# A change to a kernel

A Trainium2 kernel in Tile for eight cores. Each change is traced through the code before it is run; then its result is given, and at the end why.

## The inputs

From the reference program:

~~~python
D_MODEL = 1024
BATCH = 1
SEQ = 1024
DEPTH = 1
N_BRANCH = 4
MIX = D_MODEL // 4
ML_HEADS = 4
ML_DH = MIX // ML_HEADS
ML_CHUNK = 64
GLA_HEADS = 4
GLA_DH = MIX // GLA_HEADS
GLA_RANK = 16
GLA_TAU = 16.0
GLA_CHUNK = 16
CONF_WIDTH = 31
SC_WIDTH = 3
FFN_WIDTH = 3
FFN_HIDDEN = ((8 * D_MODEL // 3 + 255) // 256) * 256
EPS = 1e-6
IN_SPLITS = (
    ("ml_q", MIX), ("ml_k", MIX), ("ml_v", MIX), ("ml_o", MIX),
    ("ml_i", ML_HEADS), ("ml_f", ML_HEADS),
    ("gla_q", MIX), ("gla_k", MIX), ("gla_v", MIX), ("gla_r", MIX), ("gla_a", GLA_RANK),
    ("conf", 2 * MIX),
    ("sc", 3 * MIX),
    ("gate", N_BRANCH * D_MODEL),
)
IN_WIDTH = sum(w for _, w in IN_SPLITS)
kernel_name = "hybrid_gated_mlstm_gla_conformer_shortconv_block"
_drawn_inputs = setup_float32
def setup_float32(seed: int = 0) -> dict:
    key = jax.random.key(0)
    keys = list(jax.random.split(key, 40))
    def nrm(shape, scale):
        return jax.random.normal(keys.pop(), shape, jnp.float32) * scale
    L = DEPTH
    D = D_MODEL
    return {
        "x": nrm((BATCH, SEQ, D), 1.0),
        "c": nrm((BATCH, D), 1.0),
        "ada_w": nrm((L, D, 6 * D), 0.5 * D ** -0.5),
        "ada_b": nrm((L, 6 * D), 0.02),
        "tm_pre_g": 1.0 + nrm((L, D), 0.05),
        "tm_post_g": 1.0 + nrm((L, D), 0.05),
        "cm_pre_g": 1.0 + nrm((L, D), 0.05),
        "cm_post_g": 1.0 + nrm((L, D), 0.05),
        "w_in": nrm((L, D, IN_WIDTH), D ** -0.5),
        "ml_i_bias": nrm((L, ML_HEADS), 0.1),
        "ml_f_bias": 3.0 + nrm((L, ML_HEADS), 0.5),
        "ml_norm_g": 1.0 + nrm((L, MIX), 0.05),
        "w_ml_out": nrm((L, MIX, D), MIX ** -0.5),
        "gla_w_a2": nrm((L, GLA_RANK, MIX), GLA_RANK ** -0.5),
        "gla_a_bias": nrm((L, MIX), 0.1),
        "gla_norm_g": 1.0 + nrm((L, MIX), 0.05),
        "w_gla_out": nrm((L, MIX, D), MIX ** -0.5),
        "conf_dw_w": nrm((L, CONF_WIDTH, MIX), CONF_WIDTH ** -0.5),
        "conf_dw_b": nrm((L, MIX), 0.02),
        "conf_ln_g": 1.0 + nrm((L, MIX), 0.05),
        "conf_ln_b": nrm((L, MIX), 0.02),
        "w_conf_out": nrm((L, MIX, D), MIX ** -0.5),
        "conf_out_b": nrm((L, D), 0.02),
        "sc_dw_w": nrm((L, SC_WIDTH, MIX), SC_WIDTH ** -0.5),
        "w_sc_out": nrm((L, MIX, D), MIX ** -0.5),
        "merge_gate_b": nrm((L, N_BRANCH * D), 0.02),
        "w_o": nrm((L, D, D), D ** -0.5),
        "ffn_w_up": nrm((L, D, 2 * FFN_HIDDEN), D ** -0.5),
        "ffn_dw_w": nrm((L, FFN_WIDTH, 2 * FFN_HIDDEN), FFN_WIDTH ** -0.5),
        "ffn_w_down": nrm((L, FFN_HIDDEN, D), FFN_HIDDEN ** -0.5),
    }
def setup_float32(seed=0):
    import zlib
    import numpy as np
    out = dict(_drawn_inputs(seed))
    spreads = {}
    factors = {'tm_post_g': 3.828,
     'cm_pre_g': 2.903,
     'cm_post_g': 3.894,
     'ml_i_bias': 64.0,
     'ml_norm_g': 8.0,
     'gla_a_bias': 8.0,
     'gla_norm_g': 8.0,
     'conf_dw_b': 8.0,
     'conf_ln_g': 8.0,
     'conf_ln_b': 40.845,
     'conf_out_b': 29.215,
     'merge_gate_b': 8.0}
    for name, (base, spread) in spreads.items():
        noise = np.random.default_rng([zlib.crc32(name.encode()), seed]).standard_normal(out[name].shape)
        drawn = base * np.exp(spread * noise) if base else spread * noise
        out[name] = __import__('jax').numpy.asarray(drawn.astype(out[name].dtype))
    for name, factor in factors.items():
        out[name] = (out[name] * factor).astype(out[name].dtype)
    return out
def setup_inputs():
    return {k: jnp.asarray(v).astype(jnp.bfloat16) for k, v in setup_float32(0).items()}
~~~

## The kernel

This version passes the check below. Parts that the changes do not touch are left out, as marked.

~~~python
import numpy as np
import ml_dtypes
import concourse.bass as bass
import concourse.tile as tile
from concourse import mybir
from concourse import replica_groups as rgm
from concourse.libnrt import PhysicalAddress
BF = mybir.dt.bfloat16
F = mybir.dt.float32
I16 = mybir.dt.int16
A = mybir.ActivationFunctionType
O = mybir.AluOpType
X = mybir.AxisListType.X
ds = bass.ds
G8 = [list(range(8))]
EPS = 1e-6
NEG = -1e30
HW = 352
def input_shard_spec():
    return {
        "x": (None, ("core_a", "core_b", "hbm"), None),
        "c": (None, ("core_a", "core_b", "hbm")),
        "ada_w": (None, ("core_a", "core_b", "hbm"), None),
    }
# ... lines 25 to 45 left out
def kernel(tc, ins, outs):
    nc = tc.nc
    V, S, P, T = nc.vector, nc.scalar, nc.gpsimd, nc.tensor
# ... lines 49 to 54 left out
    with tc.sbuf_pool(name="sb", bufs=1) as sb, tc.psum_pool(name="ps", bufs=1) as ps:
        def psum(shape, dt, tag, bufs, name):
            return ps.tile(shape, dt, tag=tag, bufs=bufs, name=name)
        def mm(shape, name, dt=F):
            return psum(shape, dt, "mm", 4, name)
        def sm(shape, name, dt=F):
            return psum(shape, dt, "sm", 4, name)
        def t_(shape, dt, name, **k):
            return sb.tile(shape, dt, name=name, **k)
        live = []
        cap_now = [3.3]
        def ld(out, in_, cost=0.0, q=None, cap=None):
            cap = cap or cap_now[0]
            d = (q or nc.sync).dma_start(out=out, in_=in_)
            if cost:
                tot = 0.0
                for prev, c_ in reversed(live):
                    tot += c_
                    if tot >= cap:
                        tc.add_manual_dep(d.ins, prev.ins.name,
                                          mybir.DependencyInfo(mybir.DependencyClass.Sync, mybir.DependencyReason.DATA),
                                          reason="bounded DMA backlog")
                        break
                live.append((d, cost))
            return d
        def v128(name):
            return ins[name][0, :].rearrange("(r c) -> r c", c=128)
# ... lines 82 to 88 left out
        wg = [t_([128, 8, 128], BF, f"wg{b}") for b in range(4)]
        x_own = t_([128, 1024], BF, "x_own")
# ... lines 91 to 110 left out
        cob = t_([128, 1024], BF, "cob")
        ada_r = t_([128, 4096], BF, "ada_r", tag="w_up_s")
        ident, ones, negm = cb[:, 0, :], cb[:, 1, :], cb[:, 2, :]
        ndexp, ones4, d4 = cf[:, 0:512], cf[:, 512:640], cf[:, 640:644]
        oneh, ngm, nj0 = co[:, 0:8], co[:, 8:16], co[:, 16:24]
        def load_w1(j, cap=None):
            for k in (0, 4):
                ld(w1[j][:, k:k + 4], w_in[:, k:k + 4, ds(offs[j], 128)], 0.75, cap=cap)
        def load_wg(b):
            for k in (0, 4):
                ld(wg[b][:, k:k + 4], w_in[:, k:k + 4, ds(pid * 128 + 3352 + 1024 * b, 128)], 0.75)
        def row(r0, n, src, q=None):
            ld(R3[r0:r0 + n, :], src, q=q)
        ld(R1[0:6, :], ins["sc_dw_w"][0, :, :].rearrange("k (r c) -> (k r) c", c=128))
# ... lines 125 to 137 left out
        for r0, nm in ((34, "gla_norm_g"), (40, "conf_ln_g"), (42, "conf_ln_b")):
            row(r0, 2, v128(nm), q=P)
        on1 = t_([128, 128], F, "on1")
        epsh = t_([128, 8], F, "epsh")
# ... lines 142 to 156 left out
        keep = tc.keep_in_program_order
        keep(S.preload_act_table_set("natural_log_exp_and_others"))
        def a2a(dst, src, pat="R p S f -> S p R f"):
            with tc.collective(replica_groups=G8, shared_outs=[dst], sems=1) as cc:
                inc = cc.remote_dma_broadcast_einops(dst, src, remote_sem=cc.sems[0], rearrange=pat)
                cc.wait_inc(cc.sems[0], inc, acquire=[dst])
        def ag(dst, src):
            with tc.collective(replica_groups=G8, shared_outs=[dst], sems=1) as cc:
                inc = cc.remote_dma_broadcast_einops(dst, src, remote_sem=cc.sems[0], repeat="R p f -> S p R f")
                cc.wait_inc(cc.sems[0], inc, acquire=[dst])
        ET = mybir.EngineType
        with tc.manual_schedule(engines={ET.PE, ET.Activation, ET.DVE, ET.Pool}):
# ... lines 169 to 192 left out
            def mod_mm(w, n, name):
                pm = sm([128, 32], "pm" + name)
                for i in range(n):
                    T.matmul(pm[:, i:i + 1], w[:, 128 * i:128 * i + 128], cs[:], start=True, stop=True)
                mine = t_([128, n], F, "mm" + name)
                V.tensor_copy(mine[:], pm[:, 0:n])
                ev = t_([128, 8, n], F, "me" + name)
                res = t_([128, n], F, "mr" + name)
                def fin(bias):
                    V.tensor_reduce(out=res[:], in_=ev[:].rearrange("p r i -> p i r"), axis=X, op=O.add)
                    V.tensor_tensor(out=res[:], in0=res[:], in1=bias, op=O.add)
                return res, ev, mine, fin
            px = [mm([128, 4, 128], "px", BF) for _ in range(2)]
            def px_tr(i):
                for k in range(4):
                    T.transpose(px[i][:, k, :], xs[:, 512 * i + 128 * k:512 * i + 128 * k + 128], ident)
# ... lines 209 to 212 left out
            def to_cols(R, n, name):
                v = t_([128, n], F, name)
                pv = sm([128, n], "pv", BF)
                T.transpose(pv[:], R[0:n, :], ident[0:n, 0:n])
                V.tensor_copy(v[:], pv[:])
                return v
# ... lines 219 to 225 left out
            with tc.collective(replica_groups=G8, shared_outs=[ev_t[:]] + dsts, sems=5) as cc:
                incs = [cc.remote_dma_broadcast_einops(ev_t[:], mine_t[:], remote_sem=cc.sems[4], repeat="R p f -> S p R f")]
                for c in range(4):
# ... lines 229 to 234 left out
                    incs.append(cc.remote_dma_broadcast_einops(dsts[c], src, remote_sem=cc.sems[c], repeat="R p f -> S p R f"))
                cc.wait_inc(cc.sems[4], incs[0], acquire=[ev_t[:]])
                for c in range(4):
                    cc.wait_inc(cc.sems[c], incs[c + 1], acquire=[dsts[c]])
            row(38, 2, v128("conf_dw_b"))
            row(32, 2, v128("ml_norm_g"))
# ... lines 241 to 278 left out
            def diag(eng, i0):
                eng.tensor_tensor(out=dg[:, i0:i0 + 4, :], in0=ident.unsqueeze(1).to_broadcast([128, 4, 128]),
                                  in1=cw[:, i0:i0 + 4].unsqueeze(2).to_broadcast([128, 4, 128]), op=O.mult)
            for i0 in range(0, 28, 4):
                diag(P, i0)
            def modulate(k):
                o = hT[:, k // 2, :, k % 2, :]
                V.tensor_scalar(out=o, in0=o, scalar1=G1[:, k:k + 1], scalar2=SH1[:, k:k + 1], op0=O.mult, op1=O.add)
# ... lines 287 to 311 left out
            def load_dn(j, tag):
                r0, r1 = ((0, 128), (128, 256), (256, 352))[j]
                w = t_([128, 8, 1024], BF, f"w_dn{j}", tag=tag)
                for s4 in range(8):
                    ld(w[0:r1 - r0, s4], dn_d[r0:r1, s4, :], 0.8)
                w_dn.append(w)
            def proj(w, h, name, k0=0, k1=8, p_=None):
                p_ = p_ or mm([128, 512], name)
                for kt in range(k0, k1):
                    T.matmul(toks(p_), w[:, kt, :], hT[:, kt // 2, 4 * h:4 * h + 4, kt % 2, :], start=kt == 0, stop=kt == 7)
                return p_
            def toks(p_):
                return p_[:].rearrange("p (s t) -> p s t", s=4)
            gs = [t_([128, 8, 128], BF, f"gs{i}") for i in range(4)]
            gr = [t_([128, 8, 128], BF, f"gr{i}") for i in range(4)]
            def gate(b, h):
                return proj(wg[b], h, "p2")
            def gate_fin(b, h, p2):
                S.activation(gs[b][:, 4 * h:4 * h + 4, :], toks(p2), A.Tanh, scale=0.5, bias=hv[:, b:b + 1])
            def a2a_many(pairs):
                with tc.collective(replica_groups=G8, shared_outs=[d[:] for d, _, _ in pairs], sems=len(pairs)) as cc:
                    incs = []
                    for i, (d, s_, kind) in enumerate(pairs):
                        kw = {"rearrange": "R p S f -> S p R f"} if kind else {"repeat": "R p f -> S p R f"}
                        incs.append(cc.remote_dma_broadcast_einops(d[:], s_[:], remote_sem=cc.sems[i], **kw))
                    for i, (d, _, _) in enumerate(pairs):
                        cc.wait_inc(cc.sems[i], incs[i], acquire=[d[:]])
            prow = sm([128, 128], "prow")
            for kt in range(8):
# ... lines 341 to 349 left out
            pAB = [mm([128, 512], "p1") for _ in range(4)]
            def ab_step(k0, k1, js=(0, 1)):
                for kt in range(k0, k1):
                    if 0 in js and kt in (2, 3):
                        modulate(kt)
                    for i in [2 * j + h for j in js for h in range(2)]:
                        proj(w1[i // 2], i % 2, "p1", kt, kt + 1, pAB[i])
# ... lines 357 to 422 left out
            def decay(i):
                n = 32 * (i + 1)
                V.tensor_tensor(out=D3[:, :, o3[i]:o3[i] + n], in0=bg[:, :, n - 1:n].to_broadcast([128, 2, n]), in1=bg[:, :, 0:n], op=O.subtract)
# ... lines 426 to 432 left out
            PW = t_([128, 4, 128], BF, "PW")
# ... lines 434 to 470 left out
            pg_ = payb[:, 130:258].rearrange("p (a e) -> p a e", a=2)
            S.activation(sC[:, 4:8, 32:160], toks(p21), A.Copy)
            S.activation(sC[:, 5:8, 0:32], toks(p21)[:, 0:3, 96:128], A.Copy)
            p30 = proj(wg[3], 0, "p2", 0, 4)
            pSt = sm([128, 2, 130], "pSt")
            for a in range(2):
                T.matmul(pSt[:, a, :], ktm[:, 128 * a:128 * a + 128], vw[:, 2 * a:2 * a + 2, :], start=True, stop=True)
            V.tensor_copy(pm_[0:64], pSt[0:64, :, 0:65])
            V.tensor_copy(pm_[64:128], pSt[64:128, :, 65:130])
# ... lines 480 to 482 left out
            for a in range(2):
                T.transpose(pTg[:, 2 + a, :], kB[:, a, 192:320], ident)
            kdt = t_([128, 2, 128], BF, "kdt")
            V.tensor_copy(kdt[:], pTg[:, 2:4, :])
            V.tensor_copy(vtg[:], pTg[:, 0:2, :].rearrange("p a c -> p (a c)"))
            proj(wg[3], 0, "p2", 4, 8, p30)
            pSg = sm([128, 2, 128], "pSg")
            for a in range(2):
                T.matmul(pSg[:, a, :], kdt[:, a, :], vtg[:, 128 * a:128 * a + 128], start=True, stop=True)
            V.tensor_copy(pg_[0:64], pSg[0:64, :, 0:64])
            S.activation(pg_[64:128], pSg[64:128, :, 64:128], A.Copy)
            st = t_([128, 8, 140], F, "st", tag="la")
            a2a_many([(rC, sC, 1), (st, pay, 0)])
# ... lines 496 to 509 left out
            for g in range(2):
                for k in range(0, 8, 2):
                    ld(w_up[:, k:k + 2, g, :], up_d[:, k:k + 2, ds(pid * HW + 2816 * g, HW)], 0.55)
            gate_fin(3, 0, p30)
            gate_fin(3, 1, p31)
            V.tensor_scalar(out=qzg[0:64, :, 0, :], in0=rB[0:64, 0:2, :], scalar1=0.125, scalar2=None, op0=O.mult)
            V.tensor_scalar(out=qzg[64:128, :, 1, :], in0=rB[64:128, 0:2, :], scalar1=0.125, scalar2=None, op0=O.mult)
            a2a_many([(gr[3], gs[3], 1), (ev_r, mine_r, 0)])
            pQ = sm([128, 2, 2, 128], "pQ")
            for a in range(2):
                T.matmul(pQ[:, a], rA[:, 2 + a, :], qzm[:, a], start=True, stop=True)
            pS2 = sm([128, 8], "pS2")
            T.matmul(pS2[:, 0:4], bl, d4, start=True, stop=True)
            T.matmul(pS2[:, 4:8], ml_, d4, start=True, stop=True)
            colv = t_([128, 8], F, "colv")
# ... lines 525 to 571 left out
            GM = t_([128, 10, 8], F, "GM")
# ... lines 573 to 581 left out
            L = t_([128, 6, 8], F, "Lw")
# ... lines 583 to 603 left out
            def prods(eng, c0, n, w_, j0, j1):
                nj = j1 - j0
                eng.tensor_tensor(out=prod[:, j0:j1, c0:c0 + 2 * n].rearrange("p j (a e) -> p j a e", a=2),
                                  in0=stb[:, j0:j1, c0:c0 + 2 * n].rearrange("p j (a e) -> p j a e", a=2),
                                  in1=w_[:, :, j0:j1].rearrange("p a j -> p j a").unsqueeze(3).to_broadcast([128, nj, 2, n]), op=O.mult)
# ... lines 609 to 621 left out
            def conv(i):
                for k in range(31):
                    T.matmul(pc[:, i, :], dg[:, 6 + 2 * k + i, :], cu[:, i, 2 + k:130 + k], start=k == 0, stop=k == 30)
# ... lines 625 to 635 left out
            V.tensor_tensor(out=Gc[:], in0=mod_r[:, 24:32], in1=v1[:, 24:32], op=O.mult)
            us = t_([128, 2, 128], BF, "us")
            V.tensor_tensor(out=us[:], in0=psc[:], in1=scbg[:], op=O.mult)
            V.tensor_tensor(out=hx[:, 0], in0=nI[:], in1=ex3[:, 0].unsqueeze(2).to_broadcast([128, 4, 65]), op=O.mult)
            p21 = gate(2, 1)
            gate_fin(2, 1, p21)
            pC = sm([128, 258], "pC")
            for j in range(8):
                T.matmul(pC[:], ident, prod[:, j, :], start=j == 0, stop=j == 7)
            Cst = t_([128, 258], BF, "Cst")
            S.activation(Cst[:], pC[:], A.Copy)
            for i in range(2):
                S.activation(cd[:, i, :], pc[:, i, :], A.Identity, bias=v1[:, 38 + i:39 + i])
            load_dn(0, "bigD")
            mg = [t_([128, 8, 128], BF, f"mg{b}", tag=("mg0", "mg1", "gs2", "gs3")[b]) for b in range(4)]
            tsl = [slice(0, 64), slice(64, 128)]
            def branch(b, w, u):
                pys = []
                for hh in range(2):
                    py = mm([128, 4, 128], "py")
                    for k4 in range(4):
                        kt = 4 * hh + k4
                        for i in range(2):
                            T.matmul(py[:, k4, :], w[:, i, 128 * kt:128 * kt + 128], u[:, i, :], start=i == 0,
                                     stop=(i == 1 and b != 2))
                        if b == 2:
                            T.matmul(py[:, k4, :], cob[:, 128 * kt:128 * kt + 128], ones, start=False, stop=True)
                    pys.append(py)
                return pys
            def gated(b, pys, hh, t=slice(0, 128)):
                hs = slice(4 * hh, 4 * hh + 4)
                V.scalar_tensor_tensor(out=mg[b][:, hs, t], in0=gr[b][:, hs, t], scalar=1.0, in1=pys[hh][:, :, t], op0=O.add, op1=O.mult)
            p10 = gate(1, 0)
            pX = sm([128, 4, 65], "pX")
            for h in range(4):
                a, b = h // 2, h % 2
                T.matmul(pX[:, h, :], qzm[:, a, b, :], Cst[:, 65 * a:65 * a + 65], start=True, stop=True)
            pO = sm([128, 4, 64], "pO")
            for h in range(4):
# ... lines 675 to 680 left out
            H = t_([128, 8, 64], F, "H")
            hq = t_([128, 8, 64], F, "hq")
            den = t_([128, 2, 4], F, "den")
            hss = t_([128, 2, 8], F, "hss")
            hs2 = t_([128, 8], F, "hs2")
            Hn = t_([128, 8, 64], BF, "Hn")
            uT = t_([128, 4, 128], BF, "uT")
            S.activation(H[:, 4:8], pO[:], A.Copy)
            gate_fin(1, 0, p10)
            S.activation(hq[:, 4:8], pO[:], A.Square)
            bst = t_([128, 6], F, "bst")
            bag = t_([128, 4], F, "bag")
            V.tensor_tensor(out=hx[:, 1], in0=pX[:], in1=ex3[:, 1].unsqueeze(2).to_broadcast([128, 4, 65]), op=O.mult)
            V.bn_stats(bst[:], pct[:].rearrange("p a c -> p (a c)"))
            V.bn_aggr(bag[:, 0:2], bst[:])
            V.tensor_tensor(out=hx[:, 0], in0=hx[:, 0], in1=hx[:, 1], op=O.add)
            V.tensor_scalar(out=bag[:, 2:3], in0=bag[:, 1:2], scalar1=EPS, scalar2=None, op0=O.add)
            P.tensor_tensor(out=bag[:, 3:4], in0=bag[:, 2:3], in1=epsh[:, 0:1], op=O.pow)
            dn = hx[:, 0, :, 64:65].rearrange("p h o -> p (h o)")
            V.scalar_tensor_tensor(out=den[:, 0], in0=dn, scalar=-1.0, in1=dn, op0=O.mult, op1=O.max)
            V.tensor_tensor(out=den[:, 0], in0=den[:, 0], in1=ex3[:, 2], op=O.max)
            V.reciprocal(den[:, 1], den[:, 0])
            V.tensor_tensor(out=H[:, 0:4], in0=hx[:, 0, :, 0:64], in1=den[:, 1].unsqueeze(2).to_broadcast([128, 4, 64]), op=O.mult)
            S.activation(hq[:, 0:4], H[:, 0:4], A.Square)
            cn = t_([128, 256], BF, "cn")
            V.tensor_scalar(out=cn[:], in0=pct[:].rearrange("p a c -> p (a c)"), scalar1=bag[:, 0:1], scalar2=bag[:, 3:4],
                            op0=O.subtract, op1=O.mult)
            V.tensor_reduce(out=hss[:, 0, 4:8], in_=hq[:, 4:8], axis=X, op=O.add)
            V.tensor_scalar(out=hs2[:, 4:8], in0=hss[:, 0, 4:8], scalar1=1.0 / 64, scalar2=EPS, op0=O.mult, op1=O.add)
            V.tensor_reduce(out=hss[:, 0, 0:4], in_=hq[:, 0:4], axis=X, op=O.add)
            V.tensor_scalar(out=hs2[:, 0:4], in0=hss[:, 0, 0:4], scalar1=1.0 / 64, scalar2=EPS, op0=O.mult, op1=O.add)
            P.tensor_tensor(out=hss[:, 1], in0=hs2[:], in1=epsh[:], op=O.pow)
            V.tensor_tensor(out=Hn[:], in0=H[:], in1=hss[:, 1].unsqueeze(2).to_broadcast([128, 8, 64]), op=O.mult)
            V.tensor_tensor(out=og[:, 2:4], in0=og[:, 2:4], in1=rB[:, 6:8, :], op=O.mult)
            p11 = gate(1, 1)
            gate_fin(1, 1, p11)
            p00 = gate(0, 0)
            pcn = sm([128, 2, 128], "pcn", BF)
            for i in range(2):
                T.transpose(pcn[:, i, :], cn[:, 128 * i:128 * i + 128], ident)
            cv = t_([128, 2, 128], F, "cv")
            for i in range(2):
                S.activation(cv[:, i, :], pcn[:, i, :], A.Identity, scale=hv[:, 8 + i:9 + i], bias=hv[:, 10 + i:11 + i])
            ct2 = t_([128, 2, 128], F, "ct2")
            S.activation(ct2[:], cv[:], A.Tanh)
            gate_fin(0, 0, p00)
            uc = t_([128, 2, 128], BF, "uc")
            V.scalar_tensor_tensor(out=uc[:], in0=ct2[:], scalar=1.0, in1=cv[:], op0=O.add, op1=O.mult)
            p01 = gate(0, 1)
            gate_fin(0, 1, p01)
            with tc.collective(replica_groups=G8, shared_outs=[gr[b][:] for b in (2, 1, 0)], sems=3) as cc:
                incs = []
                for i, b in enumerate((2, 1, 0)):
                    incs.append(cc.remote_dma_broadcast_einops(gr[b][:], gs[b][:], remote_sem=cc.sems[i], rearrange="R p S f -> S p R f"))
                for i, b in enumerate((2, 1, 0)):
                    cc.wait_inc(cc.sems[i], incs[i], acquire=[gr[b][:]])
            pu = sm([128, 4, 128], "pu", BF)
            for i in range(4):
                T.transpose(pu[:, i, :], Hn[:, 2 * i:2 * i + 2, :].rearrange("p a b -> p (a b)"), ident)
            V.tensor_tensor(out=uT[:], in0=pu[:], in1=og[:], op=O.mult)
            keep(S.preload_act_table_set("natural_log_exp_and_others"))
            bc = [128, 8, 64]
            GB = [t_([128, 8, 64], BF, f"GB{i}", tag=("D1", "PW", "ATm")[i]) for i in range(3)]
            for i, g_ in enumerate((Gp[:], G2[:], SH2)):
                S.activation(GB[i][:], g_.unsqueeze(2).to_broadcast(bc), A.Copy)
            y3 = branch(3, w_sc, us)
            for hh in range(2):
                gated(3, y3, hh, tsl[0])
            def branch_t(b, w, u, t):
                py = mm([128, 8, 64], "py")
                for kt in range(8):
                    for i in range(2):
                        T.matmul(py[:, kt, :], w[:, i, 128 * kt:128 * kt + 128], u[:, i, t], start=i == 0, stop=(i == 1 and b != 2))
                    if b == 2:
                        T.matmul(py[:, kt, :], cob[:, 128 * kt:128 * kt + 128], ones[:, 0:64], start=False, stop=True)
                return py
            def gated_t(b, py, t):
                V.scalar_tensor_tensor(out=mg[b][:, :, t], in0=gr[b][:, :, t], scalar=1.0, in1=py[:], op0=O.add, op1=O.mult)
            def add_t(a, b, t):
                V.tensor_tensor(out=mg[a][:, :, t], in0=mg[a][:, :, t], in1=mg[b][:, :, t], op=O.add)
            def branches(t):
                return [branch_t(1, w_gla, uT[:, 2:4], t), branch_t(2, w_conf, uc, t), branch_t(0, w_ml, uT[:, 0:2], t)]
            def merge(ys, t, mid=None):
                gated_t(1, ys[0], t)
                add_t(1, 3, t)
                gated_t(2, ys[1], t)
                add_t(1, 2, t)
                if mid:
                    mid()
                gated_t(0, ys[2], t)
                add_t(0, 1, t)
            yA = branches(tsl[0])
            merge(yA, tsl[0], lambda: [gated(3, y3, hh, tsl[1]) for hh in range(2)])
            load_dn(1, "bigB0")
            def warm_on(rhs, n):
                pw = sm([128, 512], "warm")
                for i in range(n):
                    T.matmul(pw[:], ident, rhs, start=True, stop=True)
            warm_on(mg[1][:, :, 0:64], 3)
            mgd = mg[0]
            x1h = t_([128, 8, 128], BF, "x1h", tag="prod")
            h2a = [t_([128, 2, 8, 4, 64], BF, f"h2a{i}", tag=f"bigA{i}") for i in range(2)]
            h2 = [[t_([128, 4, 64], BF, f"h2{h}{c}", tag=("EqA", "EkA")[c]) for c in range(2)] for h in range(2)]
            ysq = t_([128, 2, 8, 64], BF, "ysq", tag="hq")
            wsq = t_([128, 2, 8, 64], BF, "wsq")
            wx = t_([128, 2, 8, 64], BF, "wx", tag="sA")
            wy = t_([128, 2, 8, 64], BF, "wy", tag="sB")
            wr = t_([128, 2, 8, 64], BF, "wr", tag="gr3")
            x1g = t_([128, 2, 8, 64], BF, "x1g", tag="sC")
            rst = t_([128, 4, 2, 64], F, "rst")
            qd = t_([128, 2, 64], F, "qd")
            def w_o_part(p3, h, d0):
                for i in range(p3.shape[1]):
                    for kt in range(8):
                        T.matmul(p3[:, i, :], w_o[:, kt, 128 * (d0 + i):128 * (d0 + i) + 128], mgd[:, kt, tsl[h]], start=kt == 0, stop=kt == 7)
            def colsum(sq):
                pq = sm([128, 64], "pq")
                for k in range(8):
                    T.matmul(pq[:], ones, sq[:, k, :], start=k == 0, stop=k == 7)
                return pq
            def rstd(src, i, scale, bias):
                S.activation(rst[:, i, 0, :], src, A.Ln, scale=scale, bias=cbias[:, 0:1])
                if bias is None:
                    S.activation(rst[:, i, 1, :], rst[:, i, 0, :], A.Exp, scale=-0.5)
                else:
                    S.activation(rst[:, i, 1, :], rst[:, i, 0, :], A.Exp, scale=-0.5, bias=bias)
                return rst[:, i, 1, :]
            def rows_(r_, n=8):
                return r_.unsqueeze(1).to_broadcast([128, n, 64])
            def post_sq(h, p3):
                n = p3[0].shape[1]
                sls = ((p3[0], slice(0, n)), (p3[1], slice(n, 8)))
                for p_, sl in sls:
                    S.activation(ysq[:, h, sl], p_[:], A.Square)
                    V.tensor_tensor(out=wy[:, h, sl], in0=p_[:], in1=GB[0][:, sl], op=O.mult)
                for p_, sl in sls:
                    S.activation(wsq[:, h, sl], wy[:, h, sl], A.Square)
                    V.tensor_tensor(out=wx[:, h, sl], in0=wy[:, h, sl], in1=xTo[:, sl, tsl[h]], op=O.mult)
            def post(h):
                py_ = colsum(ysq[:, h])
                r1 = rstd(py_[:], h, 0.25 / 1024, cbias[:, 1:2])
                yield
                pc_ = colsum(wx[:, h])
                pw_ = colsum(wsq[:, h])
                yield
                P.tensor_tensor(out=wr[:, h], in0=wy[:, h], in1=rows_(r1), op=O.mult)
                q = qd[:, h]
                V.tensor_tensor(out=q, in0=pw_[:], in1=r1, op=O.mult)
                V.scalar_tensor_tensor(out=q, in0=pc_[:], scalar=2.0, in1=q, op0=O.mult, op1=O.add)
                V.tensor_tensor(out=q, in0=q, in1=r1, op=O.mult)
                V.tensor_tensor(out=q, in0=q, in1=sxx[:, tsl[h]], op=O.add)
                V.tensor_scalar(out=q, in0=q, scalar1=0.0, scalar2=None, op0=O.max)
                r2 = rstd(q, 2 + h, 1.0 / 1024, None)
                V.tensor_tensor(out=x1h[:, :, tsl[h]], in0=wr[:, h], in1=xTo[:, :, tsl[h]], op=O.add)
                V.tensor_tensor(out=x1g[:, h], in0=x1h[:, :, tsl[h]], in1=GB[1][:], op=O.mult)
                for c in range(2):
                    ks = slice(4 * c, 4 * c + 4)
                    V.tensor_tensor(out=h2[h][c][:], in0=x1g[:, h, ks], in1=rows_(r2, 4), op=O.mult)
                    V.tensor_tensor(out=h2[h][c][:], in0=h2[h][c][:], in1=GB[2][:, ks], op=O.add)
                dst = [h2a[h][:, c].rearrange("p s k t -> p s (k t)") for c in range(2)]
                src = [h2[h][c][:].rearrange("p k t -> p (k t)") for c in range(2)]
                with tc.collective(replica_groups=G8, shared_outs=dst, sems=2) as cc:
                    incs = [cc.remote_dma_broadcast_einops(dst[c], src[c], remote_sem=cc.sems[c], repeat="R p f -> S p R f") for c in range(2)]
                    for c in range(2):
                        cc.wait_inc(cc.sems[c], incs[c], acquire=[dst[c]])
            x1t = [t_([66, 1024], BF, f"x1t{h}", tag=("hx", "x1t1")[h]) for h in range(2)]
            def x1_tr(h):
                n = 62 if h == 0 else 66
                px1_ = sm([128, 8, 128], "px1", BF)
                for o_, t in ((0, slice(2, 64)),) if h == 0 else ((0, slice(64, 128)), (64, slice(0, 2))):
                    for d in range(8):
                        T.transpose(px1_[o_:o_ + t.stop - t.start, d, :], x1h[:, d, t], ident)
                S.activation(x1t[h][0:n, :], px1_[0:n].rearrange("p a b -> p (a b)"), A.Copy)
# ... lines 854 to 857 left out
            post0 = post(0)
            next(post0)
            next(post0)
            yB = branches(tsl[1])
            for _ in post0:
                pass
            x1_tr(0)
            merge(yB, tsl[1])
            warm_on(x1g[:, 0], 12)
            def mid_b():
                p3b = [sm([128, 6, 64], "p3b"), sm([128, 2, 64], "p3b")]
                w_o_part(p3b[0], 1, 0)
                w_o_part(p3b[1], 1, 6)
                load_dn(2, "w_o_s")
                post_sq(1, p3b)
            def end_b():
                for _ in post(1):
                    pass
                keep(S.preload_act_table_set("silu_and_others"))
            v2 = to_cols(R2, 18, "v2")
            U = [[t_([128, 1160], BF, f"U{j}{g}", tag=(f"w1_{j}", f"wg{j}")[g]) for g in range(2)] for j in range(3)]
# ... lines 879 to 884 left out
            NT = (62, 66)
            def up(h, j, between=None, after=None):
                M = 128 if j < 2 else 96
# ... lines 888 to 915 left out
            def up_act(h, j, accs):
                M = 128 if j < 2 else 96
# ... lines 918 to 937 left out
            def gather0(dsts, srcs):
                with tc.collective(replica_groups=G8, shared_outs=dsts, sems=2, alternate_barrier_sems=True) as cc:
                    for arm in tc.SwitchCoreId([ET.Pool]):
# ... lines 941 to 946 left out
                        if me == 0:
# ... lines 948 to 951 left out
                            for i in range(2):
                                cc.wait_inc(cc.sems[i], inc, acquire=[dsts[i]])
            def down_mm(h, acts, p_, d0, n_d):
                for d in range(d0, d0 + n_d):
                    for j in range(3):
                        M = 128 if j < 2 else 96
                        for s in range(8):
                            T.matmul(p_[:, d - d0, 0:NT[h]], w_dn[j][0:M, s, 128 * d:128 * d + 128], acts[j][0:M, s, :],
                                     start=(j == 0 and s == 0), stop=(j == 2 and s == 7))
            rcol = t_([128, 2, 2], F, "rcol")
            def down_sq(h, p_, d0, n_d):
                n, sl = NT[h], slice(d0, d0 + n_d)
                S.activation(fsq[:, sl, 0:n], p_[:, :, 0:n], A.Square)
                V.tensor_tensor(out=ob[h][:, sl], in0=p_[:, :, 0:n], in1=Gc[:, sl].unsqueeze(2).to_broadcast([128, n_d, n]), op=O.mult)
            dps = {}
            def down_tr(h, d0, n_d):
                n = NT[h]
                if h not in dps:
                    dps[h] = ([sm([128, 4, 128], "po", BF) for _ in range(2)], sm([128, 8], "pqf"))
                po, pq = dps[h]
                for k in range(d0, d0 + n_d):
                    T.matmul(pq[0:n, 0:1], fsq[:, k, 0:n], ones[:, 0:1], start=k == 0, stop=k == 7)
                for d in range(d0, d0 + n_d):
                    T.transpose(po[d // 4][0:n, d % 4, :], ob[h][:, d, :], ident)
            def down_fin(h):
                n = NT[h]
                po, pq = dps[h]
                S.activation(rcol[0:n, h, 0:1], pq[0:n, 0:1], A.Ln, scale=1.0 / 1024, bias=cbias[0:n, 0:1])
                S.activation(rcol[0:n, h, 1:2], rcol[0:n, h, 0:1], A.Exp, scale=-0.5)
                hs = [po[c][0:n].rearrange("p a b -> p (a b)") for c in range(2)]
                V.scalar_tensor_tensor(out=ot[h][0][0:n], in0=hs[0], scalar=rcol[0:n, h, 1:2], in1=x1t[h][0:n, 0:512], op0=O.mult, op1=O.add)
                S.activation(ot[h][1][0:n], hs[1], A.Copy, scale=rcol[0:n, h, 1:2])
                V.tensor_tensor(out=ot[h][1][0:n], in0=ot[h][1][0:n], in1=x1t[h][0:n, 512:1024], op=O.add)
                gather0(list(land[h]), [ot[h][c][0:n] for c in range(2)])
                for c in range(2):
                    cs_ = slice(512 * c, 512 * c + 512)
                    fo = land[h][c]
                    if h == 0:
                        nc.sync.dma_start(out=out_r[2:64, :, cs_], in_=fo[0:62])
                    else:
                        nc.sync.dma_start(out=out_r[64:128, :, cs_], in_=fo[0:64])
                        nc.sync.dma_start(out=out_r[0:2, :, cs_], in_=fo[64:66])
# ... lines 994 to 1005 left out
            down_fin(0)
            down_mm(1, actB, pdb[0][:, 1:6], 1, 5)
            down_sq(1, pdb[0], 0, 6)
            down_mm(1, actB, pdb[1], 6, 2)
            down_tr(1, 0, 6)
            down_sq(1, pdb[1], 6, 2)
            down_tr(1, 6, 2)
            down_fin(1)
~~~

## The check

Each version is built for the chip and then run in the instruction-level simulator with its race detector on. The run must end, and the outputs must be finite and agree with the reference within bounds. A version can fail by a data race, a semaphore race, a deadlock, NaN or inf, wrong values, a read of memory that it has not written, or a refusal by the build. The simulator fills memory that was never written with NaN and refuses most reads of bytes that still belong to an earlier tile. Tile gives a tile its slot at its first write; tiles of one tag take their slots in the order in which the code first writes them, while other ready work may be reordered; a deadlock over slots is found when the kernel is built.

## Change 1, to the kernel above

~~~diff
--- before.py
+++ after.py
@@ -313,7 +313,7 @@
                 r0, r1 = ((0, 128), (128, 256), (256, 352))[j]
                 w = t_([128, 8, 1024], BF, f"w_dn{j}", tag=tag)
                 for s4 in range(8):
-                    ld(w[0:r1 - r0, s4], dn_d[r0:r1, s4, :], 0.8)
+                    ld(w[0:r1 - r0, s4], dn_d[r0:r1, s4, :], 0.8, cap=2.4 if j else None)
                 w_dn.append(w)
             def proj(w, h, name, k0=0, k1=8, p_=None):
                 p_ = p_ or mm([128, 512], name)
@@ -322,12 +322,24 @@
                 return p_
             def toks(p_):
                 return p_[:].rearrange("p (s t) -> p s t", s=4)
-            gs = [t_([128, 8, 128], BF, f"gs{i}") for i in range(4)]
-            gr = [t_([128, 8, 128], BF, f"gr{i}") for i in range(4)]
-            def gate(b, h):
-                return proj(wg[b], h, "p2")
+            gs = [t_([128, 2, 8, 64], BF, f"gs{i}") for i in range(4)]
+            gr = [t_([128, 2, 8, 64], BF, f"gr{i}") for i in range(4)]
+            tsl = [slice(0, 64), slice(64, 128)]
+            def gate(b, h, k0=0, k1=8, p_=None):
+                p_ = p_ or mm([128, 8, 64], "p2")
+                for kt in range(k0, k1):
+                    T.matmul(p_[:], wg[b][:, kt, :], hT[:, kt // 2, :, kt % 2, tsl[h]], start=kt == 0, stop=kt == 7)
+                return p_
             def gate_fin(b, h, p2):
-                S.activation(gs[b][:, 4 * h:4 * h + 4, :], toks(p2), A.Tanh, scale=0.5, bias=hv[:, b:b + 1])
+                S.activation(gs[b][:, h], p2[:], A.Tanh, scale=0.5, bias=hv[:, b:b + 1])
+            def gblock(bh, extra=None):
+                dst = [gr[b][:, h] for b, h in bh] + ([extra[0][:]] if extra else [])
+                with tc.collective(replica_groups=G8, shared_outs=dst, sems=len(dst)) as cc:
+                    incs = [cc.remote_dma_broadcast_einops(dst[i], gs[b][:, h], remote_sem=cc.sems[i], rearrange="R p S f -> S p R f") for i, (b, h) in enumerate(bh)]
+                    if extra:
+                        incs.append(cc.remote_dma_broadcast_einops(dst[-1], extra[1][:], remote_sem=cc.sems[len(bh)], repeat="R p f -> S p R f"))
+                    for i in range(len(dst)):
+                        cc.wait_inc(cc.sems[i], incs[i], acquire=[dst[i]])
             def a2a_many(pairs):
                 with tc.collective(replica_groups=G8, shared_outs=[d[:] for d, _, _ in pairs], sems=len(pairs)) as cc:
                     incs = []
@@ -471,7 +483,7 @@
             pg_ = payb[:, 130:258].rearrange("p (a e) -> p a e", a=2)
             S.activation(sC[:, 4:8, 32:160], toks(p21), A.Copy)
             S.activation(sC[:, 5:8, 0:32], toks(p21)[:, 0:3, 96:128], A.Copy)
-            p30 = proj(wg[3], 0, "p2", 0, 4)
+            p30 = gate(3, 0, 0, 4)
             pSt = sm([128, 2, 130], "pSt")
             for a in range(2):
                 T.matmul(pSt[:, a, :], ktm[:, 128 * a:128 * a + 128], vw[:, 2 * a:2 * a + 2, :], start=True, stop=True)
@@ -485,7 +497,7 @@
             kdt = t_([128, 2, 128], BF, "kdt")
             V.tensor_copy(kdt[:], pTg[:, 2:4, :])
             V.tensor_copy(vtg[:], pTg[:, 0:2, :].rearrange("p a c -> p (a c)"))
-            proj(wg[3], 0, "p2", 4, 8, p30)
+            gate(3, 0, 4, 8, p30)
             pSg = sm([128, 2, 128], "pSg")
             for a in range(2):
                 T.matmul(pSg[:, a, :], kdt[:, a, :], vtg[:, 128 * a:128 * a + 128], start=True, stop=True)
@@ -514,7 +526,7 @@
             gate_fin(3, 1, p31)
             V.tensor_scalar(out=qzg[0:64, :, 0, :], in0=rB[0:64, 0:2, :], scalar1=0.125, scalar2=None, op0=O.mult)
             V.tensor_scalar(out=qzg[64:128, :, 1, :], in0=rB[64:128, 0:2, :], scalar1=0.125, scalar2=None, op0=O.mult)
-            a2a_many([(gr[3], gs[3], 1), (ev_r, mine_r, 0)])
+            gblock([(3, 0), (3, 1)], (ev_r, mine_r))
             pQ = sm([128, 2, 2, 128], "pQ")
             for a in range(2):
                 T.matmul(pQ[:, a], rA[:, 2 + a, :], qzm[:, a], start=True, stop=True)
@@ -637,8 +649,6 @@
             us = t_([128, 2, 128], BF, "us")
             V.tensor_tensor(out=us[:], in0=psc[:], in1=scbg[:], op=O.mult)
             V.tensor_tensor(out=hx[:, 0], in0=nI[:], in1=ex3[:, 0].unsqueeze(2).to_broadcast([128, 4, 65]), op=O.mult)
-            p21 = gate(2, 1)
-            gate_fin(2, 1, p21)
             pC = sm([128, 258], "pC")
             for j in range(8):
                 T.matmul(pC[:], ident, prod[:, j, :], start=j == 0, stop=j == 7)
@@ -648,24 +658,6 @@
                 S.activation(cd[:, i, :], pc[:, i, :], A.Identity, bias=v1[:, 38 + i:39 + i])
             load_dn(0, "bigD")
             mg = [t_([128, 8, 128], BF, f"mg{b}", tag=("mg0", "mg1", "gs2", "gs3")[b]) for b in range(4)]
-            tsl = [slice(0, 64), slice(64, 128)]
-            def branch(b, w, u):
-                pys = []
-                for hh in range(2):
-                    py = mm([128, 4, 128], "py")
-                    for k4 in range(4):
-                        kt = 4 * hh + k4
-                        for i in range(2):
-                            T.matmul(py[:, k4, :], w[:, i, 128 * kt:128 * kt + 128], u[:, i, :], start=i == 0,
-                                     stop=(i == 1 and b != 2))
-                        if b == 2:
-                            T.matmul(py[:, k4, :], cob[:, 128 * kt:128 * kt + 128], ones, start=False, stop=True)
-                    pys.append(py)
-                return pys
-            def gated(b, pys, hh, t=slice(0, 128)):
-                hs = slice(4 * hh, 4 * hh + 4)
-                V.scalar_tensor_tensor(out=mg[b][:, hs, t], in0=gr[b][:, hs, t], scalar=1.0, in1=pys[hh][:, :, t], op0=O.add, op1=O.mult)
-            p10 = gate(1, 0)
             pX = sm([128, 4, 65], "pX")
             for h in range(4):
                 a, b = h // 2, h % 2
@@ -686,7 +678,6 @@
             Hn = t_([128, 8, 64], BF, "Hn")
             uT = t_([128, 4, 128], BF, "uT")
             S.activation(H[:, 4:8], pO[:], A.Copy)
-            gate_fin(1, 0, p10)
             S.activation(hq[:, 4:8], pO[:], A.Square)
             bst = t_([128, 6], F, "bst")
             bag = t_([128, 4], F, "bag")
@@ -696,6 +687,9 @@
             V.tensor_tensor(out=hx[:, 0], in0=hx[:, 0], in1=hx[:, 1], op=O.add)
             V.tensor_scalar(out=bag[:, 2:3], in0=bag[:, 1:2], scalar1=EPS, scalar2=None, op0=O.add)
             P.tensor_tensor(out=bag[:, 3:4], in0=bag[:, 2:3], in1=epsh[:, 0:1], op=O.pow)
+            V.tensor_reduce(out=hss[:, 0, 4:8], in_=hq[:, 4:8], axis=X, op=O.add)
+            V.tensor_scalar(out=hs2[:, 4:8], in0=hss[:, 0, 4:8], scalar1=1.0 / 64, scalar2=EPS, op0=O.mult, op1=O.add)
+            P.tensor_tensor(out=hss[:, 1, 4:8], in0=hs2[:, 4:8], in1=epsh[:, 4:8], op=O.pow)
             dn = hx[:, 0, :, 64:65].rearrange("p h o -> p (h o)")
             V.scalar_tensor_tensor(out=den[:, 0], in0=dn, scalar=-1.0, in1=dn, op0=O.mult, op1=O.max)
             V.tensor_tensor(out=den[:, 0], in0=den[:, 0], in1=ex3[:, 2], op=O.max)
@@ -705,13 +699,14 @@
             cn = t_([128, 256], BF, "cn")
             V.tensor_scalar(out=cn[:], in0=pct[:].rearrange("p a c -> p (a c)"), scalar1=bag[:, 0:1], scalar2=bag[:, 3:4],
                             op0=O.subtract, op1=O.mult)
-            V.tensor_reduce(out=hss[:, 0, 4:8], in_=hq[:, 4:8], axis=X, op=O.add)
-            V.tensor_scalar(out=hs2[:, 4:8], in0=hss[:, 0, 4:8], scalar1=1.0 / 64, scalar2=EPS, op0=O.mult, op1=O.add)
             V.tensor_reduce(out=hss[:, 0, 0:4], in_=hq[:, 0:4], axis=X, op=O.add)
             V.tensor_scalar(out=hs2[:, 0:4], in0=hss[:, 0, 0:4], scalar1=1.0 / 64, scalar2=EPS, op0=O.mult, op1=O.add)
-            P.tensor_tensor(out=hss[:, 1], in0=hs2[:], in1=epsh[:], op=O.pow)
-            V.tensor_tensor(out=Hn[:], in0=H[:], in1=hss[:, 1].unsqueeze(2).to_broadcast([128, 8, 64]), op=O.mult)
+            P.tensor_tensor(out=hss[:, 1, 0:4], in0=hs2[:, 0:4], in1=epsh[:, 0:4], op=O.pow)
             V.tensor_tensor(out=og[:, 2:4], in0=og[:, 2:4], in1=rB[:, 6:8, :], op=O.mult)
+            p21 = gate(2, 1)
+            gate_fin(2, 1, p21)
+            p10 = gate(1, 0)
+            gate_fin(1, 0, p10)
             p11 = gate(1, 1)
             gate_fin(1, 1, p11)
             p00 = gate(0, 0)
@@ -726,26 +721,7 @@
             gate_fin(0, 0, p00)
             uc = t_([128, 2, 128], BF, "uc")
             V.scalar_tensor_tensor(out=uc[:], in0=ct2[:], scalar=1.0, in1=cv[:], op0=O.add, op1=O.mult)
-            p01 = gate(0, 1)
-            gate_fin(0, 1, p01)
-            with tc.collective(replica_groups=G8, shared_outs=[gr[b][:] for b in (2, 1, 0)], sems=3) as cc:
-                incs = []
-                for i, b in enumerate((2, 1, 0)):
-                    incs.append(cc.remote_dma_broadcast_einops(gr[b][:], gs[b][:], remote_sem=cc.sems[i], rearrange="R p S f -> S p R f"))
-                for i, b in enumerate((2, 1, 0)):
-                    cc.wait_inc(cc.sems[i], incs[i], acquire=[gr[b][:]])
-            pu = sm([128, 4, 128], "pu", BF)
-            for i in range(4):
-                T.transpose(pu[:, i, :], Hn[:, 2 * i:2 * i + 2, :].rearrange("p a b -> p (a b)"), ident)
-            V.tensor_tensor(out=uT[:], in0=pu[:], in1=og[:], op=O.mult)
-            keep(S.preload_act_table_set("natural_log_exp_and_others"))
-            bc = [128, 8, 64]
-            GB = [t_([128, 8, 64], BF, f"GB{i}", tag=("D1", "PW", "ATm")[i]) for i in range(3)]
-            for i, g_ in enumerate((Gp[:], G2[:], SH2)):
-                S.activation(GB[i][:], g_.unsqueeze(2).to_broadcast(bc), A.Copy)
-            y3 = branch(3, w_sc, us)
-            for hh in range(2):
-                gated(3, y3, hh, tsl[0])
+            gblock([(2, 0), (2, 1), (1, 0), (1, 1), (0, 0)])
             def branch_t(b, w, u, t):
                 py = mm([128, 8, 64], "py")
                 for kt in range(8):
@@ -754,29 +730,43 @@
                     if b == 2:
                         T.matmul(py[:, kt, :], cob[:, 128 * kt:128 * kt + 128], ones[:, 0:64], start=False, stop=True)
                 return py
-            def gated_t(b, py, t):
-                V.scalar_tensor_tensor(out=mg[b][:, :, t], in0=gr[b][:, :, t], scalar=1.0, in1=py[:], op0=O.add, op1=O.mult)
-            def add_t(a, b, t):
-                V.tensor_tensor(out=mg[a][:, :, t], in0=mg[a][:, :, t], in1=mg[b][:, :, t], op=O.add)
+            def gated_t(b, py, h):
+                V.scalar_tensor_tensor(out=mg[b][:, :, tsl[h]], in0=gr[b][:, h], scalar=1.0, in1=py[:], op0=O.add, op1=O.mult)
+            def add_t(a, b, h):
+                V.tensor_tensor(out=mg[a][:, :, tsl[h]], in0=mg[a][:, :, tsl[h]], in1=mg[b][:, :, tsl[h]], op=O.add)
+            y3 = branch_t(3, w_sc, us, tsl[0])
+            gated_t(3, y3, 0)
+            for sl in (slice(4, 8), slice(0, 4)):
+                V.tensor_tensor(out=Hn[:, sl], in0=H[:, sl], in1=hss[:, 1, sl].unsqueeze(2).to_broadcast([128, 4, 64]), op=O.mult)
+            pu = sm([128, 4, 128], "pu", BF)
+            for c in (1, 0):
+                for i in (2 * c, 2 * c + 1):
+                    T.transpose(pu[:, i, :], Hn[:, 2 * i:2 * i + 2, :].rearrange("p a b -> p (a b)"), ident)
+                V.tensor_tensor(out=uT[:, 2 * c:2 * c + 2], in0=pu[:, 2 * c:2 * c + 2], in1=og[:, 2 * c:2 * c + 2], op=O.mult)
+            bc = [128, 8, 64]
+            GB = [t_([128, 8, 64], BF, f"GB{i}", tag=("D1", "PW", "ATm")[i]) for i in range(3)]
+            for i, g_ in enumerate((Gp[:], G2[:], SH2)):
+                S.activation(GB[i][:], g_.unsqueeze(2).to_broadcast(bc), A.Copy)
             def branches(t):
                 return [branch_t(1, w_gla, uT[:, 2:4], t), branch_t(2, w_conf, uc, t), branch_t(0, w_ml, uT[:, 0:2], t)]
-            def merge(ys, t, mid=None):
-                gated_t(1, ys[0], t)
-                add_t(1, 3, t)
-                gated_t(2, ys[1], t)
-                add_t(1, 2, t)
-                if mid:
-                    mid()
-                gated_t(0, ys[2], t)
-                add_t(0, 1, t)
+            def merge(ys, h):
+                gated_t(1, ys[0], h)
+                add_t(1, 3, h)
+                gated_t(2, ys[1], h)
+                add_t(1, 2, h)
+                gated_t(0, ys[2], h)
+                add_t(0, 1, h)
             yA = branches(tsl[0])
-            merge(yA, tsl[0], lambda: [gated(3, y3, hh, tsl[1]) for hh in range(2)])
+            merge(yA, 0)
+            p01 = gate(0, 1)
+            gate_fin(0, 1, p01)
+            gblock([(0, 1)])
+            keep(S.preload_act_table_set("natural_log_exp_and_others"))
             load_dn(1, "bigB0")
             def warm_on(rhs, n):
                 pw = sm([128, 512], "warm")
                 for i in range(n):
                     T.matmul(pw[:], ident, rhs, start=True, stop=True)
-            warm_on(mg[1][:, :, 0:64], 3)
             mgd = mg[0]
             x1h = t_([128, 8, 128], BF, "x1h", tag="prod")
             h2a = [t_([128, 2, 8, 4, 64], BF, f"h2a{i}", tag=f"bigA{i}") for i in range(2)]
@@ -785,7 +775,7 @@
             wsq = t_([128, 2, 8, 64], BF, "wsq")
             wx = t_([128, 2, 8, 64], BF, "wx", tag="sA")
             wy = t_([128, 2, 8, 64], BF, "wy", tag="sB")
-            wr = t_([128, 2, 8, 64], BF, "wr", tag="gr3")
+            wr = t_([128, 2, 8, 64], BF, "wr", tag="x_own")
             x1g = t_([128, 2, 8, 64], BF, "x1g", tag="sC")
             rst = t_([128, 4, 2, 64], F, "rst")
             qd = t_([128, 2, 64], F, "qd")
@@ -858,11 +848,13 @@
             post0 = post(0)
             next(post0)
             next(post0)
+            y3 = branch_t(3, w_sc, us, tsl[1])
             yB = branches(tsl[1])
             for _ in post0:
                 pass
             x1_tr(0)
-            merge(yB, tsl[1])
+            gated_t(3, y3, 1)
+            merge(yB, 1)
             warm_on(x1g[:, 0], 12)
             def mid_b():
                 p3b = [sm([128, 6, 64], "p3b"), sm([128, 2, 64], "p3b")]
@@ -1006,8 +998,9 @@
             down_fin(0)
             down_mm(1, actB, pdb[0][:, 1:6], 1, 5)
             down_sq(1, pdb[0], 0, 6)
-            down_mm(1, actB, pdb[1], 6, 2)
+            down_mm(1, actB, pdb[1], 6, 1)
             down_tr(1, 0, 6)
+            down_mm(1, actB, pdb[1][:, 1:2], 7, 1)
             down_sq(1, pdb[1], 6, 2)
             down_tr(1, 6, 2)
             down_fin(1)
~~~

### Trace

1. Hunks, in order.
   - `load_dn`: cap 2.4 for j 1 and 2.
   - `gs`, `gr`: become [128, 2, 8, 64]; `tsl` moves up. `gate` splits tokens instead of ranks, PSUM tag "mm". `gate_fin` writes `gs[b][:, h]`. New `gblock` takes len(dst) semaphores.
   - `p30`: two calls of `gate`.
   - `a2a_many([(gr[3], ...` becomes `gblock`, 3 semaphores.
   - `p21` and `p10` move below `cn`; `branch` and `gated` go.
   - `hss`/`hs2` pow split into 4:8 and 0:4.
   - Gate collective: five blocks, then a later one for (0, 1). `y3` becomes one half-token "py" per half. `Hn`, `pu`, `uT` are done by halves. The table preload moves; one `warm_on` goes.
   - `wr`: tag "gr3" to "x_own".
   - Second `y3` before `yB`, `gated_t(3, y3, 1)` before the merge.
   - The last `down_mm` is split into d=6 and d=7.

2. `load_dn`. With cost 0.8, the backward sum reaches about 2.4 at the third earlier load (possibly the fourth by rounding). `add_manual_dep` therefore names an already issued DMA. Can the tighter bound close a cycle? Each edge points to an earlier load, and the slot "bigB0" is requested only after the last `gate(0, 1)` in the text. A load waiting on earlier loads and earlier readers can finish.

3. `gate` shapes. `modulate` shows `hT[:, k // 2, :, k % 2, :]` with 8 ranks, and `proj` takes 4 ranks into 512 columns, so each rank has 128 tokens. The new rhs `hT[:, kt // 2, :, kt % 2, tsl[h]]` is [128, 8, 64], 512 columns, and the output is 512 fp32 = 2048 bytes, exactly one bank as the Trainium skill's PSUM page allows. kt=0 starts, kt=3 ends the first call for `p30`, kt=4 continues without start, kt=7 stops. `pSt` in between is another tile, hence another bank, so its `start=True` does not clear the bits of `p30`.

4. Layout through the exchange. `gs[b][:, h]` is [p, S, 64]; "R p S f -> S p R f" yields `gr[b][:, h]` as [p, R, 64], R being the sender, which owns 128 columns of the gate (`pid * 128`). `gated_t` pairs `gr[b][:, h]` with `py` [128, 8, 64] whose kt is the same 128-column block, and writes `mg[b][:, :, tsl[h]]`. Token halves agree for h=0 and h=1. Both halves of `gs[3]` come from `gate_fin(3, 0, p30)` and `gate_fin(3, 1, p31)`. The creation of `p31` and the first half of branch 2 lies in omitted lines; those lines are unchanged, and nothing printed contradicts their using `gate`.

5. `gblock` semaphores. First call: dst has 3 entries, sems 0, 1 for gates, and `cc.sems[len(bh)]` = 2 for `ev_r`. Second call: i = 0..4, five sends and five waits. Third call: one. Every index is below len(dst), and each semaphore has one broadcast and one wait for that broadcast's own `inc`. Could increments of two blocks satisfy one wait? Each block owns its index, so no.

6. All blocks written before sending? The second call needs gs2 both halves, gs1 both halves and gs0 half 0. `gate_fin(2, 1)`, `(1, 0)`, `(1, 1)` and `(0, 0)` precede it; the remaining gs2 half was already produced above, because the old collective sent the whole tile. `gs[0][:, 1]` is written by `gate_fin(0, 1, p01)` directly before `gblock([(0, 1)])`. In the first merge only half 0 of `gr` is read, and `gr[0][:, 1]` is first read in `merge(yB, 1)`, after its acquire.

7. Slots of `mg`. `mg[3]` takes "gs3", first written by `gated_t(3, y3, 0)`, after the first `gblock` read gs3. `mg[2]` takes "gs2", first written in `merge(yA, 0)`, after the five-block send. Sizes match: 1024 bf16 = 2048 bytes. No earlier tile still has an unissued reader.

8. `wr`. With "gr3" kept, its first write in `post(0)` would come before `gated_t(3, y3, 1)`; the diff moves it to "x_own". Both are 2048 bytes, so no growth. Does anything read x_own later? No printed line after its creation does; `post` uses `xTo` and `x1_tr` uses `x1h`. The omitted readers cannot be checked.

9. "mm" slots, four. p21, p10, p11, p00 are each evacuated by a `gate_fin` placed before `y3`. `y3` and the three of `yA` fill four; `p01` follows `merge(yA, 0)`, so `y3` has been read. The second `y3` and `yB` need four again, and their predecessors' readers (`gate_fin(0, 1)`, the merge, and any omitted `post_sq(0)`) are issued earlier. `merge(yB, 1)` follows. DVE finishes post0 without needing these tiles, so PE and DVE do not wait on each other in a circle.

10. Pool order. All three `pow` instructions, `bag`, `hss[:, 1, 4:8]` and `hss[:, 1, 0:4]`, stand before the five-block collective. `Hn` on DVE therefore needs no Pool instruction behind that collective. Each `hss` pow reads `hs2` columns written by a preceding DVE line; `hq[:, 4:8]` is written by the Square above. Together the halves cover all eight columns.

11. `pu`. For c=1 PE writes slots 2 and 3 and DVE reads them; for c=0 PE writes slots 0 and 1 of the same bank, which could collide. Both accesses are to one tile, and Tile serializes two engines on one bank within a tensor. `Hn[:, 4:8]` feeds i=2, 3 and `Hn[:, 0:4]` feeds i=0, 1, as their order requires. The uT halves then match `branches`.

12. Longer lives. `us` and `w_sc` are now read after `post0` has advanced twice. Of the printed tags claimed meanwhile, "D1", "PW", "ATm", "bigB0", "prod", "hq", "sA" and "sB" name neither. `hT` and `wg[0]` are read until `p01`; `load_dn(1, "bigB0")` and the `U` tiles come later. On ScalarE, the Tanh of `gate_fin(0, 1)` precedes the moved preload, and Ln/Exp follow it.

13. Tail. `down_mm(..., pdb[1], 6, 1)` fills index 0; `pdb[1][:, 1:2]` with d0=7 fills physical index 1. The d=7 start clears bits of a bank whose d=6 group is complete, leaving its data. `down_tr(1, 0, 6)` between uses its own tiles and data from the first `down_sq`. `down_sq(1, pdb[1], 6, 2)` follows both columns.

14. Forecast: no fault emerges. The riskiest new access is the write of `wr` into "x_own", supported by the absence of later printed readers; next is the late `gr[3]` half-1 read, closed by that same tag move. The expected result is a pass, with residual doubt over omitted users of "x_own" and the slots of `w_sc` and `hT`.

Verdict before the run: it passes the check (chance of passing: 80 in 100).

### Result

The version passed the check.

## Why change 1 passed

A near version deadlocked:

~~~text
concourse.bass_interp.DeadlockException: Deadlock detected!
Tile w_dn2_1473 (needed by I-1474, InstDMACopy from kernel.py::68) is waiting for a slot of tag 'w_o_s' of pool 'sb' (bufs=1); all of that tag's slots are held by w_o_s_343.
Tile wr_1132 (needed by I-1317, InstTensorTensor from kernel.py::814) is waiting for a slot of tag 'gr3' of pool 'sb' (bufs=1); all of that tag's slots are held by gr3_365.
If the tiles on a line above must be live at the same time, raise bufs= for their tag or give some of them another tag.
Core 0, ins I-1325, InstTensorTensor from kernel.py::822 deadlocked waiting for instruction I-1317, InstTensorTensor from kernel.py::814 to complete in instruction I-1325
[cut]
~~~

From that version to this one:

~~~diff
--- before.py
+++ after.py
@@ -708,4 +708,6 @@
             p10 = gate(1, 0)
             gate_fin(1, 0, p10)
+            p11 = gate(1, 1)
+            gate_fin(1, 1, p11)
             p00 = gate(0, 0)
             pcn = sm([128, 2, 128], "pcn", BF)
@@ -774,5 +776,5 @@
             wx = t_([128, 2, 8, 64], BF, "wx", tag="sA")
             wy = t_([128, 2, 8, 64], BF, "wy", tag="sB")
-            wr = t_([128, 2, 8, 64], BF, "wr", tag="gr3")
+            wr = t_([128, 2, 8, 64], BF, "wr", tag="x_own")
             x1g = t_([128, 2, 8, 64], BF, "x1g", tag="sC")
             rst = t_([128, 4, 2, 64], F, "rst")
~~~

The easiest place to break was the slot that `wr` takes. In this change `y3` for tokens 64 to 127 is computed after `post0` has advanced twice, and `gated_t(3, y3, 1)` reads `gr[3][:, 1]` only after `for _ in post0` has run. The write of `wr[:, h]` for h=0 sits inside that loop. With `tag="gr3"` the one slot must be released by a read that the code issues later, while that later DVE read stands behind DVE work in `post(0)` that needs `wr`, such as `in0=wr[:, h]`. That is a cycle. `tag="x_own"` removes it; both tiles take 2048 bytes per partition.

The near version's run shows the cycle: `wr_1132` is "waiting for a slot of tag 'gr3'", held by `gr3_365`, and DVE instruction I-1325 waits for I-1317, the write of `wr`. The message also lists `w_dn2_1473` waiting on 'w_o_s', likely downstream of the same stall.

That version also lacked `p11 = gate(1, 1)` and `gate_fin(1, 1, p11)`, which write `gs[1][:, 1]` before `gblock([(2, 0), (2, 1), (1, 0), (1, 1), (0, 0)])` sends it. The message does not name that gap; what it alone would do was not run.

The rule comes from the message and the code: a tag with one slot passes on only after its last reader.

The trace in hindsight. The forecast was right. Step 8 decided it: `wr` on "gr3" would be written before `gated_t(3, y3, 1)` reads `gr[3]`, and the move to "x_own" prevents that; the near run confirms the order. Step 6 covers the other restored lines, with `(1, 1)` written before the send.

On step 10: by default `cc.wait_inc` only declares the count and itself holds no engine.

No printed line contradicts the conclusion of any step.

Steps resting on left-out lines: 4 (`p31`, the first half of branch 2), 8 (readers of `x_own`), 9 (an omitted `post_sq(0)`) and 12 (the tags of `w_sc` and `hT`). The pass settles for the check the doubts about `x_own`, `w_sc` and `hT`; on the chip they are not run.

To carry over. When a change moves a tile's last read later, check every tile that takes over its tag: if the new tile's first write, or work that waits for it, precedes that read on the same engine, in an order that `tc.manual_schedule` fixes, a one-slot tag deadlocks.
